# A change to a kernel

A Trainium2 kernel in raw Bass for eight cores. Each change is traced through the code before it is run; then its result is given, and at the end why.

## The inputs

From the reference program:

~~~python
D_MODEL = 1024
BATCH = 4
SEQ = 8192
DEPTH = 2
A_WIDTH = D_MODEL // 2
CONV_WIDTH = 3
B_WIDTH = D_MODEL // 2
POOL_WINDOWS = (2, 4, 8, 16)
B_GROUPS = len(POOL_WINDOWS)
B_GROUP_DIM = B_WIDTH // B_GROUPS
EVEN_IN = 4 * A_WIDTH + 2 * B_WIDTH
EVEN_MIX = A_WIDTH + B_WIDTH
C_WIDTH = D_MODEL
C_HEADS = 8
C_HEAD_DIM = C_WIDTH // C_HEADS
CHUNK = 128
ODD_IN = 3 * C_WIDTH
N_EVEN = (DEPTH + 1) // 2
N_ODD = DEPTH // 2
EPS = 1e-6
def setup_inputs(seed: int = 0) -> dict:
    key = jax.random.key(seed)
    ks = jax.random.split(key, 16)
    f32 = jnp.float32
    nrm = lambda k, shape, s: jax.random.normal(k, shape, f32) * s
    return {
        "x": nrm(ks[0], (BATCH, SEQ, D_MODEL), 1.0),
        "pre_norm": 1.0 + nrm(ks[1], (DEPTH, D_MODEL), 0.05),
        "post_norm": 1.0 + nrm(ks[2], (DEPTH, D_MODEL), 0.05),
        "even_w_in": nrm(ks[3], (N_EVEN, D_MODEL, EVEN_IN), D_MODEL ** -0.5),
        "even_conv_w": nrm(ks[4], (N_EVEN, CONV_WIDTH, A_WIDTH), CONV_WIDTH ** -0.5),
        "even_pool_w": nrm(ks[5], (N_EVEN, B_GROUPS, B_GROUP_DIM, B_GROUP_DIM), B_GROUP_DIM ** -0.5),
        "even_pool_scale": 1.0 + nrm(ks[6], (N_EVEN, B_WIDTH), 0.1),
        "even_w_out": nrm(ks[7], (N_EVEN, EVEN_MIX, D_MODEL), EVEN_MIX ** -0.5),
        "odd_w_in": nrm(ks[8], (N_ODD, D_MODEL, ODD_IN), D_MODEL ** -0.5),
        "odd_ln_g": 1.0 + nrm(ks[9], (N_ODD, C_WIDTH), 0.05),
        "odd_ln_b": nrm(ks[10], (N_ODD, C_WIDTH), 0.02),
        "odd_w_s": nrm(ks[11], (N_ODD, C_HEADS, CHUNK, CHUNK), CHUNK ** -0.5),
        "odd_b_s": 1.0 + nrm(ks[12], (N_ODD, C_HEADS, CHUNK), 0.1),
        "odd_w_out": nrm(ks[13], (N_ODD, C_WIDTH, D_MODEL), C_WIDTH ** -0.5),
    }
~~~

## The kernel

This version passes the check below.

~~~python
import numpy as np
import concourse.bass as bass
import concourse.mybir as mybir
from concourse.bass_utils import run_bass_kernel_spmd
from contextlib import ExitStack
F32 = mybir.dt.float32
BF16 = mybir.dt.bfloat16
AF = mybir.ActivationFunctionType
ALU = mybir.AluOpType
NCORES = 8
D = 1024
T = 256
NT = 16
HAL = 16
EPS = 1e-6
NA = 115
NA2 = 384
def _chunk_order(layer):
    if layer == 0:
        a = lambda j: [j, 8 + j, 4 + j, 12 + j]
        b = lambda j: [16 + j, 20 + j]
        return a(0) + a(1) + b(0) + b(1) + b(2) + b(3) + a(2) + a(3)
    o = list(range(8, 16))
    for h in range(8):
        o += [h, 16 + h]
    return o
def _permute_w_in(w, layer):
    cols = np.concatenate([np.arange(n * 128, (n + 1) * 128) for n in _chunk_order(layer)])
    return np.ascontiguousarray(w[:, cols])
def _blocks():
    sizes, rem = [], NT
    while rem > 0:
        g = 3 if (rem >= 3 and rem != 4) else 2 if rem >= 2 else 1
        sizes.append(g)
        rem -= g
    out, t0 = [], 0
    for g in sizes:
        for l in range(2):
            for ti in range(t0, t0 + g):
                out.append((ti, l))
        t0 += g
    return out
BLOCKS = _blocks()
def _order():
    st = [("pre", -1, 0), ("tr", -1, 0)]
    for k in (0, 1):
        st += [("pre", k, 0), ("pre", k, 1), ("tr", k, 0), ("tr", k, 1)]
    for kind, j in (("A", 0), ("A", 1), ("B", 0), ("B", 1), ("B", 2), ("B", 3), ("A", 2), ("A", 3)):
        st += [(kind, -1, j), (kind, 0, j), (kind, 1, j)]
    st += [("pre", 2, 0), ("pre", 2, 1), ("out", 0, 0), ("tr", 2, 0), ("out", 0, 1), ("tr", 2, 1)]
    for k in range(2, len(BLOCKS)):
        last = k + 1 == len(BLOCKS)
        if BLOCKS[k][1] == 0:
            groups = [(kind, k, j) for j in range(4) for kind in ("A", "B")]
        else:
            st += [("V", k, 0), ("V", k, 1)]
            groups = [("H", k, h) for h in range(8)]
        for g, group in enumerate(groups):
            st.append(group)
            if g == 0:
                st.append(("out", k - 1, 0))
            if g == 2:
                st.append(("out", k - 1, 1))
            if not last and g in (3, 4):
                st.append(("pre", k + 1, g - 3))
            if not last and g in (5, 6):
                st.append(("tr", k + 1, g - 5))
    n = len(BLOCKS) - 1
    return st + [("out", n, 0), ("out", n, 1)]
ORDER = _order()
def _numbered(kinds):
    return {s: n + 1 for n, s in enumerate(s for s in ORDER if s[0] in kinds)}
def build_nc():
    TOK = NT * T
    nc = bass.Bass("TRN2", target_bir_lowering=False, dynamic_dma_scratch_size=4096)
    dt = nc.dram_tensor
    x_d = dt("x", [TOK, D], F32, kind="ExternalInput").ap()
    xh_d = dt("xh", [HAL, D], F32, kind="ExternalInput").ap()
    cst_d = dt("cst", [128, NA], F32, kind="ExternalInput").ap()
    cst2_d = dt("cst2", [128, NA2], F32, kind="ExternalInput").ap()
    gpo_d = dt("gpo", [128, 2 * D], F32, kind="ExternalInput").ap()
    bsb_d = dt("bsb", [128, D], F32, kind="ExternalInput").ap()
    wst_d = dt("wst", [128, 8, 128], F32, kind="ExternalInput").ap()
    plw_d = dt("plw", [128, 4, 128], F32, kind="ExternalInput").ap()
    win_d = [dt(f"win{l}", [D, 3 * D], F32, kind="ExternalInput").ap() for l in range(2)]
    wout_d = [dt(f"wout{l}", [D, D], F32, kind="ExternalInput").ap() for l in range(2)]
    out_d = dt("out", [TOK, D], F32, kind="ExternalOutput").ap()
    es = ExitStack()
    with es:
        def sb(name, shape, dtype):
            return es.enter_context(nc.sbuf_tensor(name, shape, dtype))
        def ps(name, shape, dtype):
            return es.enter_context(nc.psum_tensor(name, shape, dtype))
        def sem(name):
            return es.enter_context(nc.semaphore(name))
        Win = [sb(f"Win{l}", [128, 8, 3 * D], BF16) for l in range(2)]
        Wout = [sb(f"Wout{l}", [128, 8, D], BF16) for l in range(2)]
        xres = [sb(f"xres{i}", [128, 2, D], F32) for i in range(3)]
        xs = [sb(f"xs{i}", [128, 2, D], BF16) for i in range(2)]
        hT = [sb(f"hT{i}", [128, 8, T], BF16) for i in range(2)]
        yT = [sb(f"yT{i}", [128, 8, T], BF16) for i in range(2)]
        hTh = sb("hTh", [128, 8, HAL], BF16)
        hbuf = [sb(f"hbuf{j}", [128, HAL + T], F32) for j in range(4)]
        xpbuf = [sb(f"xpbuf{j}", [128, HAL + T], F32) for j in range(4)]
        tmpa = [sb(f"tmpa{i}", [128, T], F32) for i in range(2)]
        tmps = [sb(f"tmps{i}", [128, T], F32) for i in range(2)]
        tmpc = [sb(f"tmpc{i}", [128, T], F32) for i in range(2)]
        tmph = [sb(f"tmph{i}", [128, T], F32) for i in range(2)]
        tmpv = [sb(f"tmpv{i}", [128, T], F32) for i in range(2)]
        tmpz = [sb(f"tmpz{i}", [128, T], F32) for i in range(2)]
        tmpw = [sb(f"tmpw{i}", [128, HAL + T], F32) for i in range(2)]
        tmpo = [sb(f"tmpo{i}", [128, T], F32) for i in range(2)]
        junk = [sb(f"junk{i}", [128, 512], BF16) for i in range(2)]
        pooled = sb("pooled", [128, T], BF16)
        cst = sb("cstA", [128, NA], F32)
        gpo = sb("gpo_sb", [128, 2, D], F32)
        cterm = sb("cterm", [128, 8, 128], F32)
        wsT = sb("wsT_bf", [128, 8, 128], BF16)
        plw = sb("plw_bf", [128, 4, 128], BF16)
        identb = sb("identb", [128, 128], BF16)
        small = sb("small", [128, 192], F32)
        psT = [ps(f"psT{i}", [128, D], BF16) for i in range(2)]
        psG = [ps(f"psG{i}", [128, 512], F32) for i in range(4)]
        psO = [ps(f"psO{i}", [128, 512], F32) for i in range(2)]
        s_cst, s_mask, s_ones, s_halo, s_bsb, s_wst, s_plw, s_gpo = [
            sem(n) for n in ("cst_in", "mask_in", "ones_in", "halo_in", "bsb_in", "wst_in", "plw_in", "gpo_in")]
        s_x = [sem(f"x_in{i}") for i in range(3)]
        s_st = [sem(f"stored{i}") for i in range(3)]
        s_w = [[sem(f"w{l}{g}_in") for g in range(4)] for l in range(2)]
        s_zero, s_rcnt, s_ident, s_masked, s_rows, s_cterm = [
            sem(n) for n in ("zeroed", "rcnt_done", "ident_done", "masked", "rowsums", "cterm_done")]
        p_tr, p_in0, p_in1, p_mix, p_v, p_sv, p_out = [
            sem(n) for n in ("pe_tr", "pe_in0", "pe_in1", "pe_mix", "pe_v", "pe_sv", "pe_out")]
        a_sq, a_xs, a_xa, a_za, a_xp, a_zp, a_vn0, a_vn1, a_zh, a_po = [
            sem(n) for n in ("act_sq", "act_xs", "act_xa", "act_za", "act_xp", "act_zp", "act_vn0", "act_vn1",
                             "act_zh", "act_po")]
        d_var, d_xs, d_hT, d_halo, d_h, d_g, d_c1, d_c2, d_xh, d_sum, d_pool, d_edge, d_yb, d_bn, d_agg, d_lnv, d_nm, \
            d_sv, d_uz, d_ps, d_pv, d_to = [
                sem(n) for n in ("dve_var", "dve_xs", "dve_hT", "dve_halo", "dve_h", "dve_g", "dve_c1", "dve_c2",
                                 "dve_xh", "dve_sum", "dve_pool", "dve_edge", "dve_yb", "dve_bn", "dve_agg",
                                 "dve_lnv", "dve_nm", "dve_sv", "dve_uz", "dve_ps", "dve_pv", "dve_to")]
        g_r, g_c0, g_ya, g_lr, g_yh, g_pr, g_add = [
            sem(n) for n in ("pool_r", "pool_c0", "pool_ya", "pool_lr", "pool_yh", "pool_pr", "pool_add")]
        block = es.enter_context(nc.Block())
        cwc = lambda j, k: cst[:, 16 + j * 3 + k:17 + j * 3 + k]
        pscl = lambda j: cst[:, 28 + j:29 + j]
        lngc = lambda h: cst[:, 32 + h:33 + h]
        lnbc = lambda h: cst[:, 40 + h:41 + h]
        neghalf = cst[:, 112:113]
        rcnt = lambda g: small[:, 128 + g * 16:144 + g * 16]
        identf = tmpa[0][:, 0:128]
        maskv = tmpa[0][:, 128:256]
        onesf = tmpa[1][:, 0:128]
        wstf = xres[2][:, 1, :].rearrange("p (h t) -> p h t", h=8)
        cpos = [{n: p for p, n in enumerate(_chunk_order(l))} for l in range(2)]
        slot = lambda k: max(k, 0) % 2
        xbuf = lambda k: 2 if k < 0 else BLOCKS[k][0] % 3
        c_ss = lambda k, tt: small[:, slot(k) * 56 + tt:slot(k) * 56 + tt + 1]
        c_var = lambda k, tt: small[:, slot(k) * 56 + 2 + tt:slot(k) * 56 + 3 + tt]
        c_r = lambda k, tt: small[:, slot(k) * 56 + 4 + tt:slot(k) * 56 + 5 + tt]
        c_po = lambda k, tt, i: small[:, slot(k) * 56 + 8 + tt * 4 + i:slot(k) * 56 + 9 + tt * 4 + i]
        c_ln = lambda k, tt, a, b: small[:, slot(k) * 56 + 16 + tt * 20 + a:slot(k) * 56 + 16 + tt * 20 + b]
        nPre, nTr, nA, nB, nV, nH, nOut = [_numbered((kind,)) for kind in ("pre", "tr", "A", "B", "V", "H", "out")]
        realA = {s: n + 1 for n, s in enumerate(s for s in ORDER if s[0] == "A" and s[1] >= 0)}
        realB = {s: n + 1 for n, s in enumerate(s for s in ORDER if s[0] == "B" and s[1] >= 0)}
        groups = [s for s in ORDER if s[0] in ("A", "B", "V", "H")]
        pair = {s: n % 2 for n, s in enumerate(groups)}
        full = [s for s in groups if s[1] >= 0]
        nIn0 = _numbered(("A", "B", "H"))
        nIn1 = {s: n + 1 for n, s in enumerate(s for s in full if s[0] != "V")}
        sums_upto, total = {}, 0
        for s in ORDER:
            if s[0] == "B" and s[1] >= 0:
                total += s[2] + 1
                sums_upto[s] = total
        block_of = {b: k for k, b in enumerate(BLOCKS)}
        prev_full = {}
        last_in_pair = {}
        for s in groups:
            prev_full[s] = last_in_pair.get((pair[s], 1))
            last_in_pair[(pair[s], 1)] = s if s[1] >= 0 else prev_full[s]
        prev_any = {s: groups[n - 2] if n >= 2 else None for n, s in enumerate(groups)}
        @block.sync
        def _(e):
            e.dma_start(out=cst[:, :], in_=cst_d[:, :]).then_inc(s_cst, 16)
            e.dma_start(out=tmpa[0][:, 0:256], in_=cst2_d[:, 0:256]).then_inc(s_mask, 16)
            e.dma_start(out=tmpa[1][:, 0:128], in_=cst2_d[:, 256:384]).then_inc(s_ones, 16)
            e.dma_start(out=xres[2][0:HAL, 0, :], in_=xh_d[:, :]).then_inc(s_halo, 16)
            def load(ti):
                src = x_d[ti * T:(ti + 1) * T, :].rearrange("(tt p) d -> p tt d", p=128)
                e.dma_start(out=xres[ti % 3][:, :, :], in_=src).then_inc(s_x[ti % 3], 16)
            load(0)
            load(1)
            e.dma_start(out=cterm[:, :, :], in_=bsb_d.rearrange("p (h t) -> p h t", h=8)).then_inc(s_bsb, 16)
            e.dma_start(out=wstf, in_=wst_d[:, :, :]).then_inc(s_wst, 16)
            e.dma_start(out=gpo[:, :, :], in_=gpo_d.rearrange("p (l d) -> p l d", l=2)).then_inc(s_gpo, 16)
            e.wait_ge(a_xs, nPre["pre", -1, 0])
            e.wait_ge(d_xs, nPre["pre", -1, 0])
            e.wait_ge(s_masked, 9)
            e.wait_ge(s_rows, 2)
            load(2)
            for s in ORDER:
                if s[0] == "out" and s[2] == 1 and BLOCKS[s[1]][1] == 1:
                    ti = BLOCKS[s[1]][0]
                    e.wait_ge(g_add, 4 * nOut[s])
                    dst = out_d[ti * T:(ti + 1) * T, :].rearrange("(tt p) d -> p tt d", p=128)
                    e.dma_start(out=dst, in_=xres[ti % 3][:, :, :]).then_inc(s_st[ti % 3], 16)
                    if ti + 3 < NT:
                        e.wait_ge(s_st[ti % 3], 16 * (ti // 3 + 1))
                        load(ti + 3)
            for b in range(3):
                e.wait_ge(s_st[b], 16 * len(range(b, NT, 3)))
        @block.tensor
        def _(e):
            def w_ready(l, p):
                e.wait_ge(s_w[l][p // 8], 32)
            def chunk(k, l, n, dst, signal=None, count=0):
                p = cpos[l][n]
                if k < 2 or BLOCKS[k] == (0, 1):
                    w_ready(l, p)
                for dk in range(8):
                    rhs = hTh[:, dk, :] if k < 0 else hT[slot(k)][:, dk, :]
                    i = e.matmul(out=dst, lhsT=Win[l][:, dk, p * 128:(p + 1) * 128], rhs=rhs,
                                 start=(dk == 0), stop=(dk == 7))
                if signal is not None:
                    i.then_inc(signal, 1)
            def bank0_free(s):
                q = prev_any[s]
                if q is None:
                    return
                if q[0] == "A":
                    e.wait_ge(d_h, nA[q])
                elif q[0] == "B":
                    e.wait_ge(a_xp, nB[q])
                elif q[0] == "V":
                    e.wait_ge(a_vn0, nV[q])
                else:
                    e.wait_ge(d_uz, nH[q])
            def bank1_free(s):
                q = prev_full[s]
                if q is None:
                    return
                if q[0] == "A":
                    e.wait_ge(d_g, realA[q])
                elif q[0] == "B":
                    e.wait_ge(d_yb, realB[q])
                elif q[0] == "V":
                    e.wait_ge(a_vn1, nV[q])
                else:
                    e.wait_ge(a_zh, nH[q])
            def mix(s):
                e.wait_ge(a_zp, realB[s])
                e.wait_ge(d_pool, realB[s])
                if s[1] == 0:
                    e.wait_ge(d_edge, s_edge[s])
                e.matmul(out=psG[2 * pair[s] + 1][:, 256:512], lhsT=plw[:, s[2], :], rhs=pooled[:, :],
                         start=True, stop=True).then_inc(p_mix, 1)
            s_edge = {("B", 0, j): n + 1 for n, j in enumerate(range(4))}
            e.wait_ge(s_ones, 16)
            e.wait_ge(s_masked, 8)
            for h in range(8):
                i = e.matmul(out=psG[h // 4][:, (h % 4) * 128:(h % 4 + 1) * 128], lhsT=onesf, rhs=wstf[:, h, :],
                             start=True, stop=True)
                if h % 4 == 3:
                    i.then_inc(s_rows, 1)
            e.wait_ge(s_ident, 1)
            e.wait_ge(s_plw, 16)
            pend = None
            for s in ORDER:
                kind, k, j = s
                l = 0 if k < 0 else BLOCKS[k][1]
                if kind == "tr":
                    rows = HAL if k < 0 else 128
                    xk = xs[slot(k)]
                    e.wait_ge(a_xs, nPre["pre", k, j])
                    e.wait_ge(d_xs, nPre["pre", k, j])
                    if nTr[s] > 2:
                        e.wait_ge(d_hT, nTr[s] - 1 if nTr[s] == 3 else nTr[s] - 2)
                    elif nTr[s] == 2:
                        e.wait_ge(d_hT, 1)
                    for dk in range(8):
                        i = e.transpose(out=psT[j][:, dk * 128:dk * 128 + rows],
                                        in_=xk[0:rows, j, dk * 128:(dk + 1) * 128],
                                        identity=identb[0:rows, 0:rows])
                    i.then_inc(p_tr, 1)
                elif kind in ("A", "B"):
                    g0, g1 = psG[2 * pair[s]], psG[2 * pair[s] + 1]
                    W = HAL if k < 0 else T
                    if s == groups[0]:
                        e.wait_ge(s_cterm, 8)
                    e.wait_ge(d_hT, nTr["tr", k, 0 if k < 0 else 1])
                    bank0_free(s)
                    if kind == "A":
                        chunk(k, l, j, g0[:, 0:W])
                        chunk(k, l, 8 + j, g0[:, 256:256 + W], p_in0, 1)
                        if k >= 0:
                            bank1_free(s)
                            chunk(k, l, 4 + j, g1[:, 0:W])
                            chunk(k, l, 12 + j, g1[:, 256:256 + W], p_in1, 1)
                    else:
                        chunk(k, l, 16 + j, g0[:, 0:W], p_in0, 1)
                        if k >= 0:
                            bank1_free(s)
                            chunk(k, l, 20 + j, g1[:, 0:W], p_in1, 1)
                    if pend is not None:
                        mix(pend)
                        pend = None
                    if kind == "B" and k >= 0:
                        pend = s
                elif kind == "V":
                    if pend is not None:
                        mix(pend)
                        pend = None
                    e.wait_ge(d_hT, nTr["tr", k, 1])
                    if k < 6:
                        w_ready(1, 0)
                    for eh in range(2):
                        bank0_free(s) if eh == 0 else bank1_free(s)
                        dst = psG[2 * pair[s] + eh]
                        for hh in range(2):
                            for dk in range(8):
                                c = eh * 512 + hh * 256
                                i = e.matmul(out=dst[:, hh * 256:(hh + 1) * 256],
                                             lhsT=hT[slot(k)][:, dk, j * 128:(j + 1) * 128],
                                             rhs=Win[1][:, dk, c:c + 256], start=(dk == 0), stop=(dk == 7))
                        i.then_inc(p_v, 1)
                elif kind == "H":
                    g0, g1 = psG[2 * pair[s]], psG[2 * pair[s] + 1]
                    bank0_free(s)
                    chunk(k, 1, j, g0[:, 0:T], p_in0, 1)
                    bank1_free(s)
                    chunk(k, 1, 16 + j, g1[:, 0:T], p_in1, 1)
                    e.wait_ge(a_vn0 if j < 4 else a_vn1, nV["V", k, 1])
                    for tt in range(2):
                        i = e.matmul(out=g0[:, 256 + tt * 128:384 + tt * 128],
                                     lhsT=xs[slot(k)][:, tt, j * 128:(j + 1) * 128], rhs=wsT[:, j, :],
                                     start=True, stop=True)
                    i.then_inc(p_sv, 1)
                elif kind == "out":
                    if pend is not None and pend[1] == k:
                        mix(pend)
                        pend = None
                    if nOut[s] > 1:
                        e.wait_ge(d_to, 4 * (nOut[s] - 1))
                    if l == 0:
                        e.wait_ge(g_ya, max(realA["A", k, i] for i in range(4)))
                        e.wait_ge(d_yb, max(realB["B", k, i] for i in range(4)))
                    else:
                        e.wait_ge(g_yh, nH["H", k, 7])
                    if k < 3 or BLOCKS[k] == (0, 1):
                        e.wait_ge(s_w[l][3], 32)
                    for eh in range(2):
                        for hh in range(2):
                            for ck in range(8):
                                c = eh * 512 + hh * 256
                                i = e.matmul(out=psO[eh][:, hh * 256:(hh + 1) * 256],
                                             lhsT=yT[slot(k)][:, ck, j * 128:(j + 1) * 128],
                                             rhs=Wout[l][:, ck, c:c + 256], start=(ck == 0), stop=(ck == 7))
                        i.then_inc(p_out, 1)
        @block.scalar
        def _(e):
            e.wait_ge(s_zero, 9)
            e.wait_ge(s_rcnt, 1)
            for s in ORDER:
                kind, k, j = s
                l = 0 if k < 0 else BLOCKS[k][1]
                if kind == "pre":
                    rows = HAL if k < 0 else 128
                    xk = xs[slot(k)]
                    x_in = xres[xbuf(k)]
                    if k < 0:
                        e.wait_ge(s_halo, 16)
                    elif l == 0:
                        ti = BLOCKS[k][0]
                        e.wait_ge(s_x[ti % 3], 16 * (ti // 3 + 1))
                    else:
                        e.wait_ge(g_add, 4 * nOut["out", block_of[BLOCKS[k][0], 0], j])
                    if k == 0:
                        e.wait_ge(p_tr, nTr["tr", -1, 0])
                    if k >= 2:
                        e.wait_ge(p_tr, nTr["tr", k - 2, j])
                        if BLOCKS[k - 2][1] == 1:
                            e.wait_ge(p_sv, nH["H", k - 2, 7])
                    e.activation(out=xk[0:rows, j, :], in_=x_in[0:rows, j, :], func=AF.Square,
                                 accum_out=c_ss(k, j)[0:rows, :]).then_inc(a_sq, 1)
                    e.wait_ge(g_r, nPre[s])
                    e.activation(out=xk[0:rows, j, 0:512], in_=x_in[0:rows, j, 0:512], func=AF.Copy,
                                 scale=c_r(k, j)[0:rows, :]).then_inc(a_xs, 1)
                elif kind == "A":
                    g0, g1 = psG[2 * pair[s]], psG[2 * pair[s] + 1]
                    W = HAL if k < 0 else T
                    b = nA[s] % 2
                    e.wait_ge(p_in0, nIn0[s])
                    if nA[s] == 1:
                        e.wait_ge(s_ident, 1)
                        e.wait_ge(s_masked, 9)
                    if nA[s] == 2:
                        e.wait_ge(s_rows, 2)
                    if nA[s] > 2:
                        e.wait_ge(d_h, nA[s] - 2)
                    e.activation(out=tmpa[1 - b][:, 0:W], in_=g0[:, 0:W], func=AF.Copy).then_inc(a_xa, 1)
                    if k >= 0:
                        b = realA[s] % 2
                        e.wait_ge(p_in1, nIn1[s])
                        if realA[s] > 2:
                            e.wait_ge(g_ya, realA[s] - 2)
                        e.activation(out=tmps[b][:, :], in_=g1[:, 256:512], func=AF.Silu).then_inc(a_za, 1)
                elif kind == "B":
                    g0, g1 = psG[2 * pair[s]], psG[2 * pair[s] + 1]
                    W = HAL if k < 0 else T
                    e.wait_ge(p_in0, nIn0[s])
                    e.wait_ge(d_xh, max([realB[q] for q in realB if q[2] == j and nB[q] <= nB[s]], default=0)) \
                        if k >= 0 else None
                    lo = T if k < 0 else HAL
                    e.activation(out=xpbuf[j][:, lo:lo + W] if k >= 0 else xpbuf[j][:, T:T + HAL], in_=g0[:, 0:W],
                                 func=AF.Copy).then_inc(a_xp, 1)
                    if k >= 0:
                        b = realB[s] % 2
                        e.wait_ge(p_in1, nIn1[s])
                        if realB[s] > 2:
                            e.wait_ge(d_yb, realB[s] - 2)
                        e.activation(out=tmpz[b][:, :], in_=g1[:, 0:T], func=AF.Silu).then_inc(a_zp, 1)
                elif kind == "V":
                    for eh in range(2):
                        e.wait_ge(d_nm, nV[s])
                        e.activation(out=xs[slot(k)][:, j, eh * 512:(eh + 1) * 512], in_=psG[2 * pair[s] + eh][:, :],
                                     func=AF.Identity, bias=c_ln(k, j, 16, 17),
                                     scale=c_ln(k, j, 15, 16)).then_inc(a_vn0 if eh == 0 else a_vn1, 1)
                elif kind == "H":
                    b = nH[s] % 2
                    e.wait_ge(p_in1, nIn1[s])
                    if nH[s] > 2:
                        e.wait_ge(g_yh, nH[s] - 2)
                    e.activation(out=tmph[b][:, :], in_=psG[2 * pair[s] + 1][:, 0:T],
                                 func=AF.Silu).then_inc(a_zh, 1)
                elif kind == "out":
                    for eh in range(2):
                        e.wait_ge(p_out, 2 * nOut[s] - 1 + eh)
                        if nOut[s] > 1:
                            e.wait_ge(a_po, 2 * nOut[s] - 3 + eh)
                        e.activation(out=junk[eh][:, :], in_=psO[eh][:, :], func=AF.Square,
                                     accum_out=c_po(k, j, eh)).then_inc(a_po, 1)
        @block.vector
        def _(e):
            def sum_count(s, n):
                return sums_upto[s] - s[2] - 1 + n
            e.wait_ge(s_cst, 16)
            e.wait_ge(s_zero, 1)
            e.reciprocal(out=small[:, 128:192], in_=cst[:, 48:112]).then_inc(s_rcnt, 1)
            e.wait_ge(s_mask, 16)
            e.tensor_copy(out=identb[:, :], in_=identf).then_inc(s_ident, 1)
            e.wait_ge(s_wst, 16)
            for h in range(8):
                e.tensor_tensor(out=wstf[:, h, :], in0=wstf[:, h, :], in1=maskv, op=ALU.mult).then_inc(s_masked, 1)
            e.wait_ge(s_masked, 8)
            e.tensor_copy(out=wsT[:, :, :], in_=wstf).then_inc(s_masked, 1)
            e.wait_ge(s_bsb, 16)
            for h in range(8):
                e.wait_ge(s_rows, 1 + h // 4)
                e.scalar_tensor_tensor(out=cterm[:, h, :], in0=psG[h // 4][:, (h % 4) * 128:(h % 4 + 1) * 128],
                                       scalar=lnbc(h), in1=cterm[:, h, :], op0=ALU.mult,
                                       op1=ALU.add).then_inc(s_cterm, 1)
            e.wait_ge(s_zero, 9)
            nCarry = {}
            carry = 0
            nEdge = 0
            pend = None
            def yb(s):
                b = realB[s] % 2
                e.wait_ge(p_mix, realB[s])
                e.scalar_tensor_tensor(out=yT[slot(s[1])][:, 4 + s[2], :], in0=psG[2 * pair[s] + 1][:, 256:512],
                                       scalar=pscl(s[2]), in1=tmpz[b][:, :], op0=ALU.mult,
                                       op1=ALU.mult).then_inc(d_yb, 1)
            for s in ORDER:
                kind, k, j = s
                l = 0 if k < 0 else BLOCKS[k][1]
                if pend is not None and (kind in ("A", "B", "V") or (kind == "out" and k == pend[1])):
                    yb(pend)
                    pend = None
                if kind == "pre":
                    rows = HAL if k < 0 else 128
                    e.wait_ge(a_sq, nPre[s])
                    e.tensor_scalar(out=c_var(k, j), in0=c_ss(k, j), scalar1=1.0 / D, scalar2=EPS, op0=ALU.mult,
                                    op1=ALU.add).then_inc(d_var, 1)
                    e.wait_ge(g_r, nPre[s])
                    e.tensor_scalar(out=xs[slot(k)][0:rows, j, 512:1024], in0=xres[xbuf(k)][0:rows, j, 512:1024],
                                    scalar1=c_r(k, j)[0:rows, :], scalar2=None, op0=ALU.mult).then_inc(d_xs, 1)
                elif kind == "tr":
                    rows = HAL if k < 0 else 128
                    dst = hTh[:, :, :] if k < 0 else hT[slot(k)][:, :, j * 128:j * 128 + rows]
                    e.wait_ge(p_tr, nTr[s])
                    e.tensor_tensor(out=dst, in0=psT[j][:, :].rearrange("p (k t) -> p k t", k=8)[:, :, 0:rows],
                                    in1=cst[:, l * 8:(l + 1) * 8].unsqueeze(2).to_broadcast([128, 8, rows]),
                                    op=ALU.mult).then_inc(d_hT, 1)
                elif kind == "A":
                    g0, g1 = psG[2 * pair[s]], psG[2 * pair[s] + 1]
                    if k < 0:
                        e.wait_ge(a_xa, nA[s])
                        e.tensor_tensor(out=hbuf[j][:, T:T + HAL], in0=g0[:, 256:256 + HAL],
                                        in1=tmpa[1 - nA[s] % 2][:, 0:HAL], op=ALU.mult).then_inc(d_h, 1)
                        continue
                    b = realA[s] % 2
                    last = max([realA[q] for q in realA if q[2] == j and realA[q] < realA[s]], default=0)
                    if last:
                        e.wait_ge(g_c0, last)
                        e.wait_ge(d_c2, last)
                    else:
                        e.wait_ge(d_h, nA["A", -1, j])
                    e.tensor_copy(out=hbuf[j][:, 0:HAL], in_=hbuf[j][:, T:T + HAL]).then_inc(d_halo, 1)
                    e.wait_ge(a_xa, nA[s])
                    e.wait_ge(d_halo, realA[s])
                    e.tensor_tensor(out=hbuf[j][:, HAL:HAL + T], in0=g0[:, 256:512], in1=tmpa[1 - nA[s] % 2][:, :],
                                    op=ALU.mult).then_inc(d_h, 1)
                    e.wait_ge(a_za, realA[s])
                    e.tensor_tensor(out=tmps[b][:, :], in0=g1[:, 0:T], in1=tmps[b][:, :],
                                    op=ALU.mult).then_inc(d_g, 1)
                    e.wait_ge(g_c0, realA[s])
                    e.wait_ge(d_h, nA[s])
                    e.scalar_tensor_tensor(out=tmpc[b][:, :], in0=hbuf[j][:, HAL - 1:HAL - 1 + T], scalar=cwc(j, 1),
                                           in1=tmpc[b][:, :], op0=ALU.mult, op1=ALU.add).then_inc(d_c1, 1)
                    e.wait_ge(d_c1, realA[s])
                    e.scalar_tensor_tensor(out=tmpc[b][:, :], in0=hbuf[j][:, HAL:HAL + T], scalar=cwc(j, 2),
                                           in1=tmpc[b][:, :], op0=ALU.mult, op1=ALU.add).then_inc(d_c2, 1)
                elif kind == "B":
                    if k < 0:
                        continue
                    w = 2 << j
                    if not any(q[2] == j and realB[q] < realB[s] for q in realB):
                        e.wait_ge(a_xp, nB["B", -1, j])
                    else:
                        last = max(realB[q] for q in realB if q[2] == j and realB[q] < realB[s])
                        e.wait_ge(d_pool, last)
                        if k == 1:
                            e.wait_ge(d_edge, 1 + [q for q in ORDER if q[0] == "B" and q[1] == 0].index(("B", 0, j)))
                    e.tensor_copy(out=xpbuf[j][:, 0:HAL], in_=xpbuf[j][:, T:T + HAL]).then_inc(d_xh, 1)
                    src, ws, n = xpbuf[j], 1, 0
                    e.wait_ge(d_xh, realB[s])
                    e.wait_ge(a_xp, nB[s])
                    if realB[s] > 1:
                        e.wait_ge(d_pool, realB[s] - 1)
                    if nEdge:
                        e.wait_ge(d_edge, nEdge)
                    while ws < w:
                        lo, hi = HAL - (w - 2 * ws), HAL + T
                        dst = tmpw[n % 2]
                        if n:
                            e.wait_ge(d_sum, sum_count(s, n))
                        e.tensor_tensor(out=dst[:, lo:hi], in0=src[:, lo:hi], in1=src[:, lo - ws:hi - ws],
                                        op=ALU.add).then_inc(d_sum, 1)
                        src, ws, n = dst, 2 * ws, n + 1
                    e.wait_ge(d_sum, sum_count(s, n))
                    if realB[s] > 1:
                        e.wait_ge(p_mix, realB[s] - 1)
                    e.scalar_tensor_tensor(out=pooled[:, :], in0=src[:, HAL:HAL + T], scalar=1.0 / w,
                                           in1=xpbuf[j][:, HAL:HAL + T], op0=ALU.mult,
                                           op1=ALU.subtract).then_inc(d_pool, 1)
                    if k == 0:
                        t16 = tmpo[0][:, j * 16:(j + 1) * 16]
                        e.tensor_tensor(out=t16, in0=src[:, HAL:2 * HAL], in1=rcnt(j), op=ALU.mult).then_inc(d_agg, 1)
                        e.wait_ge(d_agg, nEdge + 1)
                        e.wait_ge(d_pool, realB[s])
                        e.tensor_tensor(out=pooled[:, 0:HAL], in0=t16, in1=xpbuf[j][:, HAL:2 * HAL],
                                        op=ALU.subtract).then_inc(d_edge, 1)
                        nEdge += 1
                    pend = s
                elif kind == "V":
                    for eh in range(2):
                        e.wait_ge(p_v, 2 * nV[s] - 1 + eh)
                        e.bn_stats(out=c_ln(k, j, eh * 6, eh * 6 + 6), in_=psG[2 * pair[s] + eh][:, :]).then_inc(d_bn, 1)
                    e.wait_ge(d_bn, 2 * nV[s])
                    e.bn_aggr(out=c_ln(k, j, 12, 14), in_=c_ln(k, j, 0, 12)).then_inc(d_agg, 1)
                    e.wait_ge(d_agg, nEdge + nV[s])
                    e.tensor_scalar(out=c_ln(k, j, 14, 15), in0=c_ln(k, j, 13, 14), scalar1=1.0, scalar2=EPS,
                                    op0=ALU.mult, op1=ALU.add).then_inc(d_lnv, 1)
                    e.wait_ge(g_lr, nV[s])
                    e.scalar_tensor_tensor(out=c_ln(k, j, 16, 17), in0=c_ln(k, j, 12, 13), scalar=-1.0,
                                           in1=c_ln(k, j, 15, 16), op0=ALU.mult, op1=ALU.mult).then_inc(d_nm, 1)
                elif kind == "H":
                    g0 = psG[2 * pair[s]]
                    b = nH[s] % 2
                    e.wait_ge(p_sv, nH[s])
                    if nH[s] > 2:
                        e.wait_ge(g_yh, nH[s] - 2)
                    for tt in range(2):
                        e.scalar_tensor_tensor(out=tmpv[b][:, tt * 128:(tt + 1) * 128],
                                               in0=g0[:, 256 + tt * 128:384 + tt * 128], scalar=lngc(j),
                                               in1=cterm[:, j, :], op0=ALU.mult, op1=ALU.add).then_inc(d_sv, 1)
                    e.wait_ge(a_zh, nH[s])
                    e.tensor_tensor(out=tmph[b][:, :], in0=g0[:, 0:T], in1=tmph[b][:, :],
                                    op=ALU.mult).then_inc(d_uz, 1)
                elif kind == "out":
                    e.wait_ge(a_po, 2 * nOut[s])
                    e.tensor_tensor(out=c_po(k, j, 2), in0=c_po(k, j, 0), in1=c_po(k, j, 1),
                                    op=ALU.add).then_inc(d_ps, 1)
                    e.wait_ge(d_ps, nOut[s])
                    e.tensor_scalar(out=c_po(k, j, 2), in0=c_po(k, j, 2), scalar1=1.0 / D, scalar2=EPS, op0=ALU.mult,
                                    op1=ALU.add).then_inc(d_pv, 1)
                    e.wait_ge(g_pr, nOut[s])
                    if nOut[s] == 1:
                        e.wait_ge(s_gpo, 16)
                    for q in range(4):
                        n = 4 * (nOut[s] - 1) + q
                        if n >= 2:
                            e.wait_ge(g_add, n - 1)
                        e.scalar_tensor_tensor(out=tmpo[q % 2][:, :], in0=psO[q // 2][:, (q % 2) * 256:(q % 2 + 1) * 256],
                                               scalar=c_po(k, j, 3), in1=gpo[:, l, q * 256:(q + 1) * 256], op0=ALU.mult,
                                               op1=ALU.mult).then_inc(d_to, 1)
        @block.gpsimd
        def _(e):
            e.dma_start(out=plw[:, :, :], in_=plw_d[:, :, :]).then_inc(s_plw, 16)
            e.memset(ap=small[:, :], constant=0.0).then_inc(s_zero, 1)
            def load_w(l, g):
                for dk in (0, 4):
                    if g < 3:
                        e.dma_start(out=Win[l][:, dk:dk + 4, g * D:(g + 1) * D],
                                    in_=win_d[l][dk * 128:(dk + 4) * 128, g * D:(g + 1) * D].rearrange(
                                        "(k p) n -> p k n", p=128)).then_inc(s_w[l][g], 16)
                    else:
                        e.dma_start(out=Wout[l][:, dk:dk + 4, :],
                                    in_=wout_d[l][dk * 128:(dk + 4) * 128, :].rearrange(
                                        "(k p) n -> p k n", p=128)).then_inc(s_w[l][3], 16)
            load_w(0, 0)
            for j in range(4):
                e.memset(ap=hbuf[j][:, :], constant=0.0).then_inc(s_zero, 1)
                e.memset(ap=xpbuf[j][:, :], constant=0.0).then_inc(s_zero, 1)
            load_w(0, 1)
            load_w(0, 2)
            load_w(0, 3)
            e.wait_ge(s_cst, 16)
            pend = None
            second = [("A", 1, 0), ("A", 1, 1), ("B", 1, 0), ("B", 1, 1)]
            def ya(s):
                b = realA[s] % 2
                e.wait_ge(d_c2, realA[s])
                e.wait_ge(d_g, realA[s])
                if s[1] >= 2:
                    e.wait_ge(p_out, 2 * nOut["out", s[1] - 2, 1])
                e.tensor_tensor(out=yT[slot(s[1])][:, s[2], :], in0=tmpc[b][:, :], in1=tmps[b][:, :],
                                op=ALU.mult).then_inc(g_ya, 1)
            for s in ORDER:
                kind, k, j = s
                l = 0 if k < 0 else BLOCKS[k][1]
                if pend is not None and (kind in ("A", "B", "V") or (kind == "out" and k == pend[1])):
                    ya(pend)
                    pend = None
                if kind == "pre":
                    e.wait_ge(d_var, nPre[s])
                    e.tensor_tensor(out=c_r(k, j), in0=c_var(k, j), in1=neghalf, op=ALU.pow).then_inc(g_r, 1)
                elif kind == "A" and k >= 0:
                    b = realA[s] % 2
                    e.wait_ge(d_h, nA[s])
                    if realA[s] > 2:
                        e.wait_ge(g_ya, realA[s] - 2)
                    e.tensor_scalar(out=tmpc[b][:, :], in0=hbuf[j][:, HAL - 2:HAL - 2 + T], scalar1=cwc(j, 0),
                                    scalar2=0.0, op0=ALU.mult, op1=ALU.add).then_inc(g_c0, 1)
                    pend = s
                elif kind == "V":
                    e.wait_ge(d_lnv, nV[s])
                    e.tensor_tensor(out=c_ln(k, j, 15, 16), in0=c_ln(k, j, 14, 15), in1=neghalf,
                                    op=ALU.pow).then_inc(g_lr, 1)
                elif kind == "H":
                    b = nH[s] % 2
                    e.wait_ge(d_sv, 2 * nH[s])
                    e.wait_ge(d_uz, nH[s])
                    if k >= 2:
                        e.wait_ge(p_out, 2 * nOut["out", k - 2, 1])
                    e.tensor_tensor(out=yT[slot(k)][:, j, :], in0=tmpv[b][:, :], in1=tmph[b][:, :],
                                    op=ALU.mult).then_inc(g_yh, 1)
                elif kind == "out":
                    e.wait_ge(d_pv, nOut[s])
                    e.tensor_tensor(out=c_po(k, j, 3), in0=c_po(k, j, 2), in1=neghalf, op=ALU.pow).then_inc(g_pr, 1)
                    for q in range(4):
                        e.wait_ge(d_to, 4 * (nOut[s] - 1) + q + 1)
                        xq = xres[xbuf(k)][:, j, q * 256:(q + 1) * 256]
                        e.tensor_tensor(out=xq, in0=xq, in1=tmpo[q % 2][:, :], op=ALU.add).then_inc(g_add, 1)
                if s in second:
                    load_w(1, second.index(s))
    return nc
def _host_consts(core, pre_norm, post_norm, conv_w, pool_scale, ln_g, ln_b):
    c = np.zeros((128, NA), np.float32)
    for l in range(2):
        c[:, l * 8:(l + 1) * 8] = pre_norm[l].reshape(8, 128).T
    c[:, 16:28] = conv_w.reshape(3, 4, 128).transpose(2, 1, 0).reshape(128, 12)
    c[:, 28:32] = pool_scale.reshape(4, 128).T
    c[:, 32:40] = ln_g.reshape(8, 128).T
    c[:, 40:48] = ln_b.reshape(8, 128).T
    pos = np.arange(16)
    for g, w in enumerate((2, 4, 8, 16)):
        cnt = np.minimum(pos + 1, w) if core % 2 == 0 else np.full(16, w)
        c[:, 48 + g * 16:48 + (g + 1) * 16] = cnt.astype(np.float32)[None, :]
    c[:, 112:114] = -0.5
    return c
def _host_consts2():
    c = np.zeros((128, NA2), np.float32)
    c[:, 0:128] = np.eye(128, dtype=np.float32)
    s = np.arange(128)
    c[:, 128:256] = (s[:, None] <= s[None, :]).astype(np.float32)
    c[:, 256:384] = 1.0
    return c
_NC_CACHE = {}
def kernel(**inputs):
    a = {k: np.ascontiguousarray(np.asarray(v, dtype=np.float32)) for k, v in inputs.items()}
    xf = a["x"].reshape(-1, D)
    if "nc" not in _NC_CACHE:
        _NC_CACHE["nc"] = build_nc()
    nc = _NC_CACHE["nc"]
    TOK = NT * T
    gpo = np.ascontiguousarray(np.broadcast_to(a["post_norm"].reshape(1, 2 * D), (128, 2 * D)))
    bsb = np.ascontiguousarray(np.broadcast_to(a["odd_b_s"][0].reshape(1, D), (128, D)))
    wst = np.ascontiguousarray(a["odd_w_s"][0].transpose(2, 0, 1))
    plw = np.ascontiguousarray(a["even_pool_w"][0].transpose(1, 0, 2))
    win0p = _permute_w_in(a["even_w_in"][0], 0)
    win1p = _permute_w_in(a["odd_w_in"][0], 1)
    in_maps = []
    for c in range(NCORES):
        lo = c * TOK
        if c % 2 == 0:
            xh = np.zeros((HAL, D), np.float32)
        else:
            xh = np.ascontiguousarray(xf[lo - HAL:lo])
        in_maps.append({
            "x": np.ascontiguousarray(xf[lo:lo + TOK]),
            "xh": xh,
            "cst": _host_consts(c, a["pre_norm"], a["post_norm"], a["even_conv_w"][0], a["even_pool_scale"][0],
                                a["odd_ln_g"][0], a["odd_ln_b"][0]),
            "cst2": _host_consts2(),
            "gpo": gpo, "bsb": bsb, "wst": wst, "plw": plw,
            "win0": win0p, "win1": win1p,
            "wout0": a["even_w_out"][0], "wout1": a["odd_w_out"][0],
        })
    res = run_bass_kernel_spmd(nc, in_maps, core_ids=list(range(NCORES)))
    out = np.concatenate([np.asarray(r["out"]) for r in res.results], axis=0)
    return out.reshape(a["x"].shape).astype(np.float32)
~~~

## The check

Each version is built for the chip and then run in the instruction-level simulator with its race detector on. The run must end, and the outputs must be finite and agree with the reference within bounds. A version can fail by a data race, a semaphore race, a deadlock, NaN or inf, wrong values, a read of memory that it has not written, or a refusal by the build. The simulator fills memory that was never written with NaN and refuses most reads of bytes that still belong to an earlier tile. The race detector takes semaphore waits and drains, with what follows from them, as order. Queue order serves between TensorE's matmuls and transposes, except in the row-tile case below; on another engine it does not order a compute instruction's write after an earlier compute instruction's read, whatever the distance. It also counts as data races, when nothing orders them, two engines on one PSUM bank and 32-partition quadrant, reads included; two matmuls from different row tiles of one tiling mode into one bank and quadrant; and two Pool instructions in which different Q7 cores both read or both write the same 16 partitions, the cores being counted from each operand's start partition. A wait on an engine's compute instruction covers its earlier compute instructions. Most reads of SBUF or PSUM bytes last written under another tensor's name are refused, padding included.

## Change 1, to the kernel above

~~~diff
--- before.py
+++ after.py
@@ -255,6 +255,14 @@
                     e.wait_ge(d_edge, s_edge[s])
                 e.matmul(out=psG[2 * pair[s] + 1][:, 256:512], lhsT=plw[:, s[2], :], rhs=pooled[:, :],
                          start=True, stop=True).then_inc(p_mix, 1)
+            def spatial(s):
+                k, h = s[1], s[2]
+                e.wait_ge(a_vn0 if h < 4 else a_vn1, nV["V", k, 1])
+                for tt in range(2):
+                    i = e.matmul(out=psG[2 * pair[s]][:, 256 + tt * 128:384 + tt * 128],
+                                 lhsT=xs[slot(k)][:, tt, h * 128:(h + 1) * 128], rhs=wsT[:, h, :],
+                                 start=True, stop=True)
+                i.then_inc(p_sv, 1)
             s_edge = {("B", 0, j): n + 1 for n, j in enumerate(range(4))}
             e.wait_ge(s_ones, 16)
             e.wait_ge(s_masked, 8)
@@ -330,12 +338,10 @@
                     chunk(k, 1, j, g0[:, 0:T], p_in0, 1)
                     bank1_free(s)
                     chunk(k, 1, 16 + j, g1[:, 0:T], p_in1, 1)
-                    e.wait_ge(a_vn0 if j < 4 else a_vn1, nV["V", k, 1])
-                    for tt in range(2):
-                        i = e.matmul(out=g0[:, 256 + tt * 128:384 + tt * 128],
-                                     lhsT=xs[slot(k)][:, tt, j * 128:(j + 1) * 128], rhs=wsT[:, j, :],
-                                     start=True, stop=True)
-                    i.then_inc(p_sv, 1)
+                    if j > 0:
+                        spatial(("H", k, j - 1))
+                    if j == 7:
+                        spatial(s)
                 elif kind == "out":
                     if pend is not None and pend[1] == k:
                         mix(pend)
@@ -471,12 +477,26 @@
                 e.scalar_tensor_tensor(out=yT[slot(s[1])][:, 4 + s[2], :], in0=psG[2 * pair[s] + 1][:, 256:512],
                                        scalar=pscl(s[2]), in1=tmpz[b][:, :], op0=ALU.mult,
                                        op1=ALU.mult).then_inc(d_yb, 1)
+            def conv(s):
+                b, j = realA[s] % 2, s[2]
+                e.wait_ge(g_c0, realA[s])
+                e.wait_ge(d_h, nA[s])
+                e.scalar_tensor_tensor(out=tmpc[b][:, :], in0=hbuf[j][:, HAL - 1:HAL - 1 + T], scalar=cwc(j, 1),
+                                       in1=tmpc[b][:, :], op0=ALU.mult, op1=ALU.add).then_inc(d_c1, 1)
+                e.wait_ge(d_c1, realA[s])
+                e.scalar_tensor_tensor(out=tmpc[b][:, :], in0=hbuf[j][:, HAL:HAL + T], scalar=cwc(j, 2),
+                                       in1=tmpc[b][:, :], op0=ALU.mult, op1=ALU.add).then_inc(d_c2, 1)
+            conv_of = None
             for s in ORDER:
                 kind, k, j = s
                 l = 0 if k < 0 else BLOCKS[k][1]
                 if pend is not None and (kind in ("A", "B", "V") or (kind == "out" and k == pend[1])):
                     yb(pend)
                     pend = None
+                if conv_of is not None and (kind == "V" or (kind == "out" and k == conv_of[1])
+                                            or (kind == "A" and j == conv_of[2])):
+                    conv(conv_of)
+                    conv_of = None
                 if kind == "pre":
                     rows = HAL if k < 0 else 128
                     e.wait_ge(a_sq, nPre[s])
@@ -514,13 +534,9 @@
                     e.wait_ge(a_za, realA[s])
                     e.tensor_tensor(out=tmps[b][:, :], in0=g1[:, 0:T], in1=tmps[b][:, :],
                                     op=ALU.mult).then_inc(d_g, 1)
-                    e.wait_ge(g_c0, realA[s])
-                    e.wait_ge(d_h, nA[s])
-                    e.scalar_tensor_tensor(out=tmpc[b][:, :], in0=hbuf[j][:, HAL - 1:HAL - 1 + T], scalar=cwc(j, 1),
-                                           in1=tmpc[b][:, :], op0=ALU.mult, op1=ALU.add).then_inc(d_c1, 1)
-                    e.wait_ge(d_c1, realA[s])
-                    e.scalar_tensor_tensor(out=tmpc[b][:, :], in0=hbuf[j][:, HAL:HAL + T], scalar=cwc(j, 2),
-                                           in1=tmpc[b][:, :], op0=ALU.mult, op1=ALU.add).then_inc(d_c2, 1)
+                    if conv_of is not None:
+                        conv(conv_of)
+                    conv_of = s
                 elif kind == "B":
                     if k < 0:
                         continue
@@ -562,6 +578,9 @@
                         e.tensor_tensor(out=pooled[:, 0:HAL], in0=t16, in1=xpbuf[j][:, HAL:2 * HAL],
                                         op=ALU.subtract).then_inc(d_edge, 1)
                         nEdge += 1
+                    if conv_of is not None:
+                        conv(conv_of)
+                        conv_of = None
                     pend = s
                 elif kind == "V":
                     for eh in range(2):
@@ -640,7 +659,7 @@
             for s in ORDER:
                 kind, k, j = s
                 l = 0 if k < 0 else BLOCKS[k][1]
-                if pend is not None and (kind in ("A", "B", "V") or (kind == "out" and k == pend[1])):
+                if pend is not None and (kind in ("B", "V") or (kind == "out" and k == pend[1])):
                     ya(pend)
                     pend = None
                 if kind == "pre":
@@ -653,6 +672,8 @@
                         e.wait_ge(g_ya, realA[s] - 2)
                     e.tensor_scalar(out=tmpc[b][:, :], in0=hbuf[j][:, HAL - 2:HAL - 2 + T], scalar1=cwc(j, 0),
                                     scalar2=0.0, op0=ALU.mult, op1=ALU.add).then_inc(g_c0, 1)
+                    if pend is not None:
+                        ya(pend)
                     pend = s
                 elif kind == "V":
                     e.wait_ge(d_lnv, nV[s])
~~~

### Trace

1. The diff in order.
   - PE: new `spatial(s)`, holding the two `wsT` matmuls into `psG[2 * pair[s]][:, 256:512]`, its `a_vn0`/`a_vn1` wait and the `p_sv` increment.
   - PE, "H": the inline matmuls become `spatial(("H", k, j - 1))`, plus `spatial(s)` at j = 7.
   - DVE: new `conv(s)` with the two conv taps (`tmpc`, `hbuf`, `d_c1`, `d_c2`) and a holder `conv_of`.
   - DVE, top of loop: flush `conv_of` at "V", at its own block's "out", or at an "A" with the same j.
   - DVE, "A": the taps go; the older `conv_of` is run after `d_g`, and s is kept.
   - DVE, "B" end: flush.
   - Pool: "A" leaves the top flush; `ya(pend)` now follows the new `g_c0` instruction.

2. PE, `spatial` values. The H groups of a block alternate pairs. With V0 on pair p, V1 is on 1-p, H0 on p, H1 on 1-p. PE now issues u0, z0, [out k-1,0], u1, z1, sv0, u2, z2, sv1, [out k-1,1], u3, z3, sv2, and so on to u7, z7, sv6, sv7. `p_sv` rises in the order H0..H7, so `e.wait_ge(p_sv, nH[s])` on DVE still means its own group, and nH["H", k, 7] still means that all of the block's reads of `xs` are done.

3. Could u2 overwrite psG[2p] before sv0 is consumed? H2's `bank0_free` has prev_any = H0 and waits `d_uz` nH[H0]. DVE raises that after `p_sv` for H0, which PE raised during H1, earlier on its queue. For H7, sv7 precedes the next block; that block's second group waits `d_uz` for H7. Neither overwrite nor circle: closed by `e.wait_ge(d_uz, nH[q])`.

4. Does another engine touch bank psG[2p] while sv0 runs later than before? ACT in "H" reads only `psG[2 * pair[s] + 1][:, 0:T]`. DVE reads g0, both halves, only after `p_sv`. The chunks of H1 go to the other pair. The Trainium skill's PSUM page says that a starting matmul clears has_written over bank and quadrant but leaves data; the u0 group has finished its eight matmuls by then, so its sums stay. No collision.

5. `xs[slot(k)]` is read later. Its next writer is ACT at pre k+2, which waits `p_sv` nH["H", k, 7] where `BLOCKS[k - 2][1] == 1`; DVE's half write follows through `a_sq` and `g_r`. Ordered.

6. Is there a circle through "out", "pre" or "tr"? PE out(k-1,0) stands between H0 and H1 and waits `d_to` of the preceding out, which DVE finished before H0. PE out(k-1,1), after H2, waits `d_to` of out(k-1,0); DVE reaches that after H0, needing sv0, already issued at H1. PE tr(k+1,0), after H5, needs pre(k+1,0), which stands after H3 on ACT, DVE and Pool; DVE's H3 needs sv3, issued at PE's H4. PE tr(k+1,1), after H6, needs pre(k+1,1) after H4, hence sv4, issued at H5. PE's H3 needs `d_uz` of H1, hence sv1 from H2. ACT's H2 needs `g_yh` of H0, hence sv0. Every arrow points backward on PE's queue.

7. DVE and Pool, first trips. realA: A(0,0)=1, A(1,0)=2, A(0,1)=3, A(1,1)=4, A(0,2)=5, A(1,2)=6, A(0,3)=7, A(1,3)=8.
   - A(0,0): `conv_of` = 1. Pool: c0 for 1, pend = 1.
   - A(1,0): same j, so DVE runs conv 1 (`g_c0` ≥ 1), `d_c2` = 1. The halo copy waits `g_c0` ≥ 1 and `d_c2` ≥ 1: met. Pool: c0 for 2 after `d_h`, then ya 1.
   - A(-1,1): j = 1 against 0, no flush; `continue`. Pool does nothing.
   - A(0,1): ACT writes `tmps[1]` after `g_ya` ≥ 1: met. DVE makes `d_h`, `d_g`, then conv 2. Pool: c0 for 3 after `g_ya` ≥ 1, then ya 2 after `d_c2` ≥ 2.
   - A(1,1): DVE runs conv 3 at the top, needing `g_c0` ≥ 3, which Pool gives before ya 2. ACT's Silu waits `g_ya` ≥ 2: met. Pool: c0 for 4, ya 3.
   - B(-1,0): DVE continues, Pool waits in ya 4 for `d_c2` ≥ 4. B(0,0): DVE finishes `pooled`, then conv 4. Nothing in that B needs Pool, so ya 4 ends.

8. The end of the start-up. A(1,3) is real 8: conv 7 runs at the top, ya 7 follows c0 for 8. `conv_of` = 8 and pend = 8 remain over pre 2 and out(0,·); those have k = 0 against 1, so no flush. Does out(0,0) on PE starve? It needs `g_ya` ≥ 7, already issued. A(2,0) is real 9: ACT needs `g_ya` ≥ 7; DVE then runs conv 8 after `d_g`; Pool does c0 for 9, then ya 8. PE's out(1,0), after A(2,0), needs `g_ya` ≥ 8: supplied with no wait on that out. Closed.

9. A middle and the last trip. In block 2, A(2,1) is real 10, then out(1,1), then B(2,1), at whose end conv 10 runs; Pool waits in ya 10 at B(2,1), then goes to pre(3,0). DVE's B(2,1) needs `p_mix` ≥ 9 from PE, issued in A(2,1); nothing needs ya 10. The next A, real 11, asks `g_ya` ≥ 9. Every steady layer-0 block ends with B3, so `conv_of` is None before a "V" or the next block's A, in the last layer-0 block too. `d_c1` and `d_c2` rise in realA order, so `e.wait_ge(d_c1, realA[s])` counts its own tap.

10. Reuse of buffers while a conv is held. `tmpc[b]`: c0 for n waits `g_ya` ≥ n-2, and ya n-2 waited for `d_c2` ≥ n-2, so the earlier taps have ended. `hbuf[j]`: the halo copy waits `d_c2` ≥ last for the same j, and the full write waits `d_halo` after it; a held conv with the same j is flushed above. Within conv, `g_c0`, `d_h` and `d_c1` order the reads after the writes. `tmps[b]`: ACT waits `g_ya`. The VectorE page warns that same-engine read-after-write needs a wait; each moved tap keeps its own.

11. Legality and `yT`. Operands are those moved, all fp32 in SBUF for conv and bf16 for spatial, with no new tensor. ya 8 writes `yT[1]`, block 1, first use; later ones keep `e.wait_ge(p_out, 2 * nOut["out", s[1] - 2, 1])`. The mix and yb paths are unaltered, and PE's bank waits use `d_h`, `d_g` and `d_yb`, none of which follows a held conv that still needs that PE work.

12. Weighing: no race, circle or miscount was found. The riskiest new access is the held conv across A(1,3), pre 2 and out(0,·) to A(2,0), closed by `g_ya` ≥ 7 being met at A(1,3); next is the late sv write, closed by `d_uz`. The forecast is that the version passes.

Verdict before the run: it passes the check (chance of passing: 94 in 100).

### Result

The version passed the check.

## Why change 1 passed

A near version deadlocked:

~~~text
DeadlockException: Deadlock detected!
simulate(): machine quiescent with 5 timeline(s) still parked — deadlock:
  Core 0: DVE waits for an instruction of its own.
  Core 0: DVE is stuck at I-12822 (EventSemaphore, just before kernel.py:528): dve_c2 (Sem152) is 0 and must be >= 1. DVE I-12833 (TensorScalarPtr, kernel.py:487) would add 1, but comes 11 instructions after this wait, on the same engine; 63 more instructions would add to it.
[cut]
~~~

From that version to this one:

~~~diff
--- before.py
+++ after.py
@@ -494,5 +494,6 @@
                     yb(pend)
                     pend = None
-                if conv_of is not None and (kind == "V" or (kind == "out" and k == conv_of[1])):
+                if conv_of is not None and (kind == "V" or (kind == "out" and k == conv_of[1])
+                                            or (kind == "A" and j == conv_of[2])):
                     conv(conv_of)
                     conv_of = None
~~~

The riskiest place is the deferred pair of convolution taps, now held in `conv_of` until a later group. DVE's halo copy for an "A" with the same j waits `e.wait_ge(d_c2, last)`, and `d_c2` is raised only by `conv` on that same DVE queue. `_order` puts ("A", 0, 0) directly before ("A", 1, 0), both j = 0, so with real numbers 1 and 2 the second waits `d_c2` ≥ 1 while conv 1 is still held. The added clause `(kind == "A" and j == conv_of[2])` issues conv 1 before that wait.

The near version lacks only this clause. There conv 1 would run after `d_g` of the second A, behind the wait. Its message shows just that: DVE "waits for an instruction of its own", `dve_c2` is 0 and must be ≥ 1, and the instruction that would raise it comes 11 instructions later on the same engine. The Trainium skill's PSUM page calls the VectorE queue strict FIFO, so a wait must not precede its only early producer.

On PE, sv for H0 now follows u1 and z1, but H2 takes that bank only after `d_uz` of H0, which follows `p_sv`. Pool's later `ya` still precedes the c0 two A groups on, through `g_ya`.

On a chip. No chip run of this version is shown, and a pass in the simulator leaves that open.

The trace in hindsight. The forecast was right. Step 7 decided it: it ran A(1,0), found conv 1 flushed by the same j, and only then the `d_c2` ≥ 1 wait met. Step 8 covers the repeat at A(1,3).

Step 6 is right in "Every arrow points backward on PE's queue": out(k-1,1) follows H2 on PE, and DVE reaches its `d_to` work for out(k-1,0) after H0, needing sv0, which PE issues earlier, at H1. No listed arrow fails.

The pass settles the doubts of steps 3, 6 and 9 for the simulator: no bank conflict, no circle, no miscount there. No step rested on left-out lines.

To carry over. When an instruction that raises a semaphore is deferred on an in-order engine, find every wait on that semaphore on the same engine and check that the deferred instruction is flushed before each one whose count needs its increment, including for start-up orders where two groups with the same index stand next to each other.
